# A change to a kernel

A Trainium2 kernel in raw Bass. Each change is traced through the code before it is run; then its result is given, and at the end why.

## The inputs

From the reference program:

~~~python
D_MODEL = 1024
BATCH = 1
SEQ = 1024
DEPTH = 1
HEAD_DIM = 64
RW_HEADS = 8
RW_WIDTH = RW_HEADS * HEAD_DIM
NSA_HEADS = 8
NSA_KV_HEADS = 2
NSA_GROUP = NSA_HEADS // NSA_KV_HEADS
NSA_WIDTH = NSA_HEADS * HEAD_DIM
NSA_KV_WIDTH = NSA_KV_HEADS * HEAD_DIM
MIX_WIDTH = RW_WIDTH + NSA_WIDTH
RW_DECAY_LORA = 64
RW_ICLR_LORA = 64
RW_GATE_LORA = 128
CMP_LEN = 32
CMP_STRIDE = 16
CMP_HIDDEN = 256
SEL_BLOCK = 64
SEL_TOPK = 8
SEL_Q_BLOCK = 64
WINDOW = 256
Q_BLOCK = 128
ROPE_THETA = 10000.0
N_EXPERTS = 32
TOP_K = 4
D_FF = 1024
SWIGLU_LIMIT = 7.0
SWIGLU_ALPHA = 1.702
MOE_ROW_BLOCK = 128
NORM_EPS = 1e-6
LNX_EPS = 64e-5
FORCE_SCORE = 1e6
NEG_INF = -1e30
IN_SPLITS = (RW_WIDTH, RW_WIDTH, RW_WIDTH, NSA_WIDTH, NSA_KV_WIDTH, NSA_KV_WIDTH, NSA_KV_WIDTH, NSA_KV_WIDTH, NSA_KV_WIDTH, NSA_KV_WIDTH, 3 * NSA_HEADS)
N_IN = 3 * RW_WIDTH + NSA_WIDTH + 6 * NSA_KV_WIDTH + 3 * NSA_HEADS
kernel_name = 'hybrid_rwkv7_nsa_moe'
~~~

The reference program's inputs, by name, type and shape:

~~~text
x: float32 [1, 1024, 1024]
ln1_g: float32 [1, 1024]
w_in: float32 [1, 1024, 2840]
rw_mu_rkv: float32 [1, 3, 512]
rw_mu_wag: float32 [1, 3, 1024]
rw_w0: float32 [1, 512]
rw_w1: float32 [1, 1024, 64]
rw_w2: float32 [1, 64, 512]
rw_a0: float32 [1, 512]
rw_a1: float32 [1, 1024, 64]
rw_a2: float32 [1, 64, 512]
rw_g1: float32 [1, 1024, 128]
rw_g2: float32 [1, 128, 512]
rw_k_k: float32 [1, 512]
rw_k_a: float32 [1, 512]
rw_r_k: float32 [1, 8, 64]
rw_lnx_g: float32 [1, 512]
rw_lnx_b: float32 [1, 512]
nsa_qn_g: float32 [1, 64]
nsa_kn_g: float32 [1, 3, 64]
nsa_pe: float32 [1, 2, 32, 64]
nsa_cmp_w1: float32 [1, 2, 32, 64, 256]
nsa_cmp_w2: float32 [1, 2, 256, 64]
w_out: float32 [1, 1024, 1024]
ln2_g: float32 [1, 1024]
moe_wr: float32 [1, 1024, 32]
moe_br: float32 [1, 32]
moe_w1: float32 [1, 32, 1024, 2048]
moe_b1: float32 [1, 32, 2048]
moe_w2: float32 [1, 32, 1024, 1024]
moe_b2: float32 [1, 32, 1024]
~~~

## The kernel

This version passes the check below. Parts that the changes do not touch are left out, as marked.

~~~python
import concourse.bass as bass
from concourse import mybir
from contextlib import ExitStack
import numpy as np
F32 = mybir.dt.float32
I32 = mybir.dt.int32
ALU = mybir.AluOpType
ACT = mybir.ActivationFunctionType
AX = mybir.AxisListType
P = 128
D = 1024
S = 1024
NT = S // P
DC = D // P
BANK = 512
EPS = 1e-6
N_EXP = 32
TOP_K = 4
# ... lines 19 to 31 left out
def sems(nc, ctx, names, prefix=""):
    names = names.split()
    return dict(zip(names, sem_list(nc, ctx, [prefix + n for n in names])))
def chained(eng, sem):
    count = [0]
    def link(ins):
        count[0] += 1
        ins.then_inc(sem, 1)
        eng.wait_ge(sem, count[0])
    return link
def route_phase(nc, T):
    with ExitStack() as ctx:
        sb = lambda n, s, dt=F32: ctx.enter_context(nc.sbuf_tensor(n, s, dt))
        pb = lambda n, s: ctx.enter_context(nc.psum_tensor(n, s, F32))
# ... lines 46 to 72 left out
        dst = sb("dst", [P, TOP_K, NT])
# ... lines 74 to 78 left out
        PO = pb("PO", [P, 2, D])
        PT = pb("PT", [P, 2, BANK])
        PL = pb("PL", [P, BANK])
        PC = pb("PC", [P, BANK])
        q = sems(nc, ctx, "r_ld_w r_ld_x r_ld_c r_po r_x2 r_ss r_ms r_sq r_h r_st_x r_st_ha r_st_hb r_st_x0 r_st_h0 r_tp r_hT r_lg "
# ... lines 84 to 104 left out
        def _(act):
# ... lines 106 to 109 left out
            for i in range(NT):
# ... lines 111 to 117 left out
                for g in range(2):
# ... lines 119 to 121 left out
                    nc.scalar.activation(hT[:, i % 2, 4 * g:4 * g + 4, :], PT[:, g, :].rearrange("p (a b) -> p a b", b=P),
                                         ACT.Copy).then_inc(q["r_hT"], 1)
# ... lines 124 to 126 left out
        def _(pe):
# ... lines 128 to 134 left out
                        last = nc.tensor.matmul(PO[:, i % 2, n * BANK:(n + 1) * BANK], T["yT"][:, k, i * P:(i + 1) * P],
                                                wout[:, k, n * BANK:(n + 1) * BANK], start=(k == 0), stop=(k == DC - 1))
                last.then_inc(q["r_po"], 1)
            def logits(i):
                pe.wait_ge(q["r_h"], i + 1)
                for g in range(2):
                    if i:
                        pe.wait_ge(q["r_hT"], 2 * (i - 1) + g + 1)
                    for c in range(4):
                        last = nc.tensor.transpose(PT[:, g, c * P:(c + 1) * P],
                                                   hrow[:, i % 2, (4 * g + c) * P:(4 * g + c + 1) * P], T["ident"][:, :])
# ... lines 146 to 171 left out
        def _(dve):
            link = chained(dve, q["r_dve"])
            dve.wait_ge(q["r_ld_c"], 16 * 5)
            for i in range(NT):
# ... lines 176 to 178 left out
                nc.vector.tensor_tensor(x2[:, i, :], PO[:, i % 2, :], x2[:, i, :], ALU.add).then_inc(q["r_x2"], 1)
# ... lines 180 to 225 left out
            for j in range(TOP_K):
                link(nc.vector.tensor_scalar(pick[:, :, :], rank[:, :, :], float(j), None, ALU.is_equal))
                link(nc.vector.tensor_tensor(poskf[:, :, :], pick[:, :, :], posf[:, :, :], ALU.mult))
                link(nc.vector.tensor_reduce(dst[:, j, :], poskf[:, :, :], AX.X, ALU.add))
# ... lines 230 to 233 left out
            nc.vector.tensor_copy(dsti[:, :, :], dst[:, :, :]).then_inc(q["r_ent"], 1)
# ... lines 235 to 263 left out
GROUP = 2 * P
WIDTHS = (128, 144, 160, 192, GROUP)
FC = D_FF // P
def expert_pass(nc, T, first):
    tag = "x1_" if first else "x2_"
    with ExitStack() as ctx:
        sb = lambda n, s, dt=F32: ctx.enter_context(nc.sbuf_tensor(tag + n, s, dt))
        pb = lambda n, s: ctx.enter_context(nc.psum_tensor(tag + n, s, F32))
# ... lines 272 to 282 left out
        yT = sb("yT", [P, DC, GROUP])
# ... lines 284 to 288 left out
        PT = pb("PT", [P, 2, BANK])
        q = sems(nc, ctx, "bias_in gathered0 gathered1 turned0 turned1 hT_copy hT_ready u_done u_used glu_ready sig_ready "
# ... lines 291 to 314 left out
        def groups(eng, body, before=None):
# ... lines 316 to 339 left out
        def _(sp):
            for j in range(6):
                sp.sem_inc(free[j], 1)
# ... lines 343 to 354 left out
            groups(sp, load)
            sp.wait_ge(q["bias_in"], 16)
        @block.tensor
        def _(pe):
            seconds = pe.alloc_register(tag + "pe_seconds")
            pe.reg_mov(seconds, 0)
            def turn(n, count, wait_back):
                if wait_back:
                    pe.wait_ge(q["back_used"], n if first else n + 1)
                pe.wait_ge(q["gathered0"], 16 * n + 16)
                for c in range(DC):
                    last = nc.tensor.transpose(PT[:, c // 4, (c % 4) * P:(c % 4 + 1) * P], hg[:, 0, c * P:(c + 1) * P],
                                               T["ident"][:, :])
                last.then_inc(q["turned0"], 1)
                def second():
                    pe.wait_ge(q["gathered1"], 16 * pe.snap(seconds) + 16)
                    pe.wait_ge(q["hT_copy"], n + 1)
                    for c in range(DC):
                        last = nc.tensor.transpose(PT[:, c // 4, (c % 4) * P:(c % 4 + 1) * P], hg[:, 1, c * P:(c + 1) * P],
                                                   T["ident"][:, :])
                    last.then_inc(q["turned1"], 1)
                    pe.reg_add(seconds, seconds, 1)
                if first:
                    with pe.If(count > P):
                        second()
                    with pe.Else():
                        pe.sem_inc(q["turned1"], 1)
                else:
                    second()
# ... lines 384 to 396 left out
            def down(n, N, ahead):
                def back(pair):
# ... lines 399 to 403 left out
                    for c in (2 * pair, 2 * pair + 1):
                        for g in range(2 if N > P else 1):
                            last = nc.tensor.transpose(PT[:, g, (c % 4) * P:(c % 4 + 1) * P], yT[:, c, g * P:(g + 1) * P],
                                                       T["ident"][:, :])
# ... lines 408 to 428 left out
            def group(n, e, j, count, ahead):
                if not first:
                    turn(n, count, True)
                pe.wait_ge(q["hT_ready"], n + 1)
                by_width(pe, count, lambda N: up(n, N, ahead))
                if ahead:
                    turn(n + 1, ahead[1](), True)
                by_width(pe, count, lambda N: down(n, N, ahead))
            groups(pe, group, lambda: turn(0, count_of(pe, 0), False))
        @block.scalar
        def _(act):
            def copy_turned(n, count):
                act.wait_ge(q["turned0"], n + 1)
                whole = PT[:, :, :].rearrange("p a (b c) -> p (a b) c", c=P)
                nc.scalar.activation(hT[:, :, 0:P], whole, ACT.Copy).then_inc(q["hT_copy"], 1)
                def second():
                    act.wait_ge(q["turned1"], n + 1)
                    nc.scalar.activation(hT[:, :, P:GROUP], whole, ACT.Copy).then_inc(q["hT_ready"], 1)
                if first:
                    with act.If(count > P):
                        second()
                    with act.Else():
                        act.wait_ge(q["hT_copy"], n + 1)
                        act.sem_inc(q["hT_ready"], 1)
# ... lines 453 to 458 left out
            def outputs(n, N):
                for pair in range(4):
                    act.wait_ge(q["y_done"], 4 * n + pair + 1)
                    for c in range(2):
                        f = 2 * pair + c
                        last = nc.scalar.activation(yT[:, f, 0:N], PY[:, pair % 2, c, 0:N], ACT.Identity,
# ... lines 465 to 474 left out
            groups(act, group, lambda: copy_turned(0, count_of(act, 0)))
        @block.vector
        def _(dve):
            seconds = dve.alloc_register(tag + "dve_seconds")
            dve.reg_mov(seconds, 0)
            dve.sem_inc(q["u_used"], 4)
            dve.sem_inc(q["back_used"], 1)
            dve.sem_inc(q["yT_ready"], 2)
            LINKS = 3 + 2 * FC
            nc.vector.memset(yT[:, :, :], 0.0).then_inc(q["init"], 1)
# ... lines 485 to 501 left out
            def finish(n, N):
                for half in range(2):
# ... lines 504 to 509 left out
                    for g in range(2 if N > P else 1):
                        last = nc.vector.tensor_scalar(ysb[:, g, cols], PT[:, g, :], gate[:, g:g + 1], None, ALU.mult)
# ... lines 512 to 514 left out
            def group(n, e, j, count, ahead):
# ... lines 516 to 521 left out
                dve.sem_inc(q["held"], 1)
# ... lines 523 to 526 left out
            groups(dve, group)
        @block.gpsimd
        def _(pool):
# ... lines 530 to 535 left out
            def hold(sem, value):
                pool.wait_ge(sem, value)
                pool.sem_inc(q["held"], 1)
# ... lines 539 to 592 left out
            groups(pool, group, lambda: fetch(0, 0, 0, count_of(pool, 0), 3))
            hold(q["scat0"], 16)
            hold(q["scat1"], 16 * pool.snap(seconds_out) + 16)
HD = 64
# ... lines 597 to 604 left out
def norm_phase(nc, T):
    with ExitStack() as ctx:
        sb = lambda n, s, dt=F32: ctx.enter_context(nc.sbuf_tensor(n, s, dt))
# ... lines 608 to 611 left out
        PT = ctx.enter_context(nc.psum_tensor("n_PT", [P, 4, BANK], F32))
        q = sems(nc, ctx, "n_c n_ss n_ms n_sq n_rs n_xn n_tp n_ev_a n_ev_d")
# ... lines 614 to 616 left out
        def _(sp):
            for i in range(NT):
                sp.dma_start(xt[:, i, :], T["x"][0, i * P:(i + 1) * P, :]).then_inc(loaded[i], 16)
            sp.dma_start(T["ident"][:, :], T["c_ident"]).then_inc(q["n_c"], 16)
            sp.dma_start(g1[:, :], T["ln1_cols"]).then_inc(q["n_c"], 16)
        @block.scalar
        def _(act):
# ... lines 624 to 631 left out
            for u in range(1, 2 * DC, 2):
                act.wait_ge(q["n_tp"], u + 1)
                c, half = u // 2, u % 2
                nc.scalar.activation(T["xnT"][:, c, 1 + half * BANK:1 + (half + 1) * BANK], PT[:, u % 4, :], ACT.Copy,
                                     scale=g1[:, c:c + 1]).then_inc(q["n_ev_a"], 1)
        @block.vector
        def _(dve):
# ... lines 639 to 647 left out
            for u in range(0, 2 * DC, 2):
                dve.wait_ge(q["n_tp"], u + 1)
                c = u // 2
                nc.vector.tensor_scalar(T["xnT"][:, c, 1:1 + BANK], PT[:, u % 4, :], g1[:, c:c + 1], None,
                                        ALU.mult).then_inc(q["n_ev_d"], 1)
        @block.tensor
        def _(pe):
            pe.wait_ge(q["n_c"], 32)
            for u in range(2 * DC):
# ... lines 657 to 660 left out
                for t in range(4):
                    i = 4 * half + t
                    last = nc.tensor.transpose(PT[:, u % 4, t * P:(t + 1) * P], xt[:, i, c * P:(c + 1) * P], T["ident"][:, :])
                last.then_inc(q["n_tp"], 1)
def nsa_project_phase(nc, T, N):
    with ExitStack() as ctx:
        sb = lambda n, s, dt=F32: ctx.enter_context(nc.sbuf_tensor(n, s, dt))
        pb = lambda n, s: ctx.enter_context(nc.psum_tensor(n, s, F32))
        W = sb("p_W", [P, DC, NSA_COLS])
        heads = sb("p_heads", [P, 2, HEADS12, HD])
# ... lines 671 to 680 left out
        PT = pb("p_PT", [P, 4, BANK])
        q = sems(nc, ctx, "p_w p_c p_mm p_eva p_evd p_sum p_sq p_dve p_n p_r p_tp p_out p_gate p_gl")
# ... lines 683 to 695 left out
        def _(pe):
            def project(i):
# ... lines 698 to 702 left out
                for n, (a, b) in enumerate(bounds):
# ... lines 704 to 707 left out
            def transposes(i):
# ... lines 709 to 715 left out
                for p in range(4):
                    nc.tensor.transpose(PT[:, 0, p * P:(p + 1) * P],
                                        heads[:, s, 2 * p:2 * p + 2, :].rearrange("p a b -> p (a b)"), T["ident"][:, :])
                    nc.tensor.transpose(PT[:, 1, p * P:(p + 1) * P],
                                        rot[:, s, 2 * p:2 * p + 2, :].rearrange("p a b -> p (a b)"), T["ident"][:, :])
                    nc.tensor.transpose(PT[:, 2, p * P:(p + 1) * P], twice(rotk[:, s, p, :, :]), T["ident"][:, :])
                    last = nc.tensor.transpose(PT[:, 3, p * P:(p + 1) * P],
                                               twice(cmp_in[:, s, p, :, :]), T["ident"][:, :])
# ... lines 724 to 730 left out
        def _(act):
            for i in range(NT):
# ... lines 733 to 736 left out
                for c in range(2):
                    nc.scalar.activation(cmp_in[:, s, :, c, :], PP[:, 1, 0:256].rearrange("p (a b) -> p a b", b=HD), ACT.Copy)
                nc.scalar.activation(heads[:, s, 8:10, :].rearrange("p a b -> p (a b)"), PP[:, 1, 256:384], ACT.Copy)
                nc.scalar.activation(heads[:, s, 10:12, :].rearrange("p a b -> p (a b)"), PP[:, 2, 0:128], ACT.Copy)
                nc.scalar.activation(N["vs"][:, i, :], PP[:, 1, 384:512], ACT.Copy)
                nc.scalar.activation(N["vw"][:, i, :], PP[:, 2, 128:256], ACT.Copy)
                nc.scalar.activation(N["gates"][:, i, :], PP[:, 2, 256:280], ACT.Copy).then_inc(q["p_eva"], 1)
# ... lines 744 to 747 left out
                view = lambda g: PT[:, g, :].rearrange("p (a b) -> p a b", b=P)
                nc.scalar.activation(N["qT"][:, :, tok], view(0), ACT.Copy).then_inc(q["p_out"], 1)
                nc.scalar.activation(N["qrT"][:, :, tok], view(1), ACT.Copy).then_inc(q["p_out"], 1)
                nc.scalar.activation(N["kT"][:, :, tok], view(2), ACT.Copy).then_inc(q["p_out"], 1)
                nc.scalar.activation(N["cT"][0:HD, :, 1 + i * P:1 + (i + 1) * P], PT[0:HD, 3, :].rearrange("p (a b) -> p a b", b=P),
                                     ACT.Copy).then_inc(q["p_out"], 1)
                nc.scalar.activation(N["cT"][HD:P, :, i * P:(i + 1) * P], PT[HD:P, 3, :].rearrange("p (a b) -> p a b", b=P),
                                     ACT.Copy).then_inc(q["p_out"], 1)
# ... lines 756 to 758 left out
        def _(dve):
            link = chained(dve, q["p_dve"])
            dve.wait_ge(q["p_c"], 16 * 5)
            for i in range(NT):
                s = i % 2
                H = heads[:, s, :, :]
# ... lines 765 to 767 left out
                nc.vector.tensor_copy(heads[:, s, 0:8, :].rearrange("p a b -> p (a b)"), PP[:, 0, :]).then_inc(q["p_evd"], 1)
# ... lines 769 to 776 left out
                for j, (a, b) in enumerate(((0, QH), (QH, QH + 2), (QH + 2, HEADS12))):
# ... lines 778 to 785 left out
                R = rot[:, s, :, :]
# ... lines 787 to 795 left out
def compress_phase(nc, T, N):
    with ExitStack() as ctx:
        sb = lambda n, s, dt=F32: ctx.enter_context(nc.sbuf_tensor(n, s, dt))
        pb = lambda n, s: ctx.enter_context(nc.psum_tensor(n, s, F32))
# ... lines 800 to 812 left out
        PO = pb("c_PO", [P, BANK])
        PT = pb("c_PT", [P, BANK])
        q = sems(nc, ctx, "c_w c_pet c_pete c_b c_be c_h c_g c_o c_v c_ms c_sq c_k c_kt c_dve")
# ... lines 816 to 824 left out
        def _(pe):
            pe.wait_ge(q["c_w"], 16 * 6)
            nc.tensor.transpose(PT[:, 0:32], pe_rows[:, :], T["ident"][0:32, 0:32]).then_inc(q["c_pet"], 1)
# ... lines 828 to 845 left out
            for i in range(2):
                for h in range(2):
                    u = 2 * i + h
                    for f in range(2):
                        last = nc.tensor.matmul(PO[0:N_CMP, u * HD:(u + 1) * HD],
# ... lines 851 to 854 left out
            for h in range(2):
                last = nc.tensor.transpose(PT[:, BANK // 2 + h * N_CMP:BANK // 2 + (h + 1) * N_CMP],
                                           kc2[:, h, :, :].rearrange("p a b -> p (a b)"), T["ident"][0:N_CMP, 0:N_CMP])
# ... lines 858 to 868 left out
        def _(dve):
            link = chained(dve, q["c_dve"])
            dve.wait_ge(q["c_pet"], 1)
            nc.vector.tensor_copy(peT[:, :], PT[:, 0:32]).then_inc(q["c_pete"], 1)
# ... lines 873 to 875 left out
            link(nc.vector.tensor_copy(kc[:, :, :], PO[0:N_CMP, 0:2 * HD].rearrange("p (a b) -> p a b", b=HD)))
            nc.vector.tensor_copy(N["vcmp"][:, :, :], PO[0:N_CMP, 2 * HD:4 * HD].rearrange("p (a b) -> p a b", b=HD))
# ... lines 878 to 888 left out
            nc.vector.tensor_copy(N["kcT"][:, :, :], PT[:, BANK // 2:BANK // 2 + 2 * N_CMP].rearrange("p (a b) -> p a b", b=N_CMP))
def attention_phase(nc, T, N):
    KW = S + 3 * P
    with ExitStack() as ctx:
        sb = lambda n, s, dt=F32: ctx.enter_context(nc.sbuf_tensor(n, s, dt))
        pb = lambda n, s: ctx.enter_context(nc.psum_tensor(n, s, F32))
# ... lines 895 to 899 left out
        lower16 = sb("a_lower", [P, 16, 16])
        sc = sb("a_sc", [P, 4, N_CMP])
        pc = sb("a_pc", [P, 4, N_CMP])
        pcT = sb("a_pcT", [N_CMP, 4, P])
        small = sb("a_small", [P, 4, 4])
        ps = sb("a_ps", [P, 65])
        imp = sb("a_imp", [P, 16])
        c1 = sb("a_c1", [P, 16, 16])
# ... lines 908 to 927 stand in the diff
        def banks_of(i):
            tiles = [(j, S * 0 + j) for j in range(i + 1)]
            wins = [j for j in range(max(0, i - 2), i + 1)]
            cols = [("s", j, j * P) for j, _ in tiles] + [("w", j, S + (j - i + 2) * P) for j in wins]
            return [cols[a:a + 4] for a in range(0, len(cols), 4)]
        heads = [(i, kv, g) for i, kv in steps for g in range(4)]
        group_base = {}
        n = 0
        for u, (i, kv, g) in enumerate(heads):
            group_base[u] = n
            n += len(banks_of(i))
        @block.sync
        def _(sp):
            for dst, src in ((cmask, T["c_cmask"]), (cpen, T["c_cpen"]), (free16, T["c_free"]), (force16, T["c_force"])):
                sp.dma_start(dst[:, :, :], src.rearrange("(t p) n -> p t n", p=P)).then_inc(q["a_c"], 16)
            sp.dma_start(wpen[:, :], T["c_wpen"]).then_inc(q["a_c"], 16)
            sp.dma_start(lower16[:, :, :].rearrange("p a b -> p (a b)"), T["c_lower16"].broadcast_to([P, 256])).then_inc(q["a_c"], 16)
        @block.tensor
        def _(pe):
            def cmp_scores(s):
# ... lines 948 to 953 stand in the diff
                    if g == 1:
                        last.then_inc(q["a_half"], 1)
                        pe.wait_ge(q["a_half"], s + 1)
# ... lines 957 to 968 stand in the diff
                                            start=True, stop=True)
                last.then_inc(q["a_co"], 1)
            def scores(u):
                i, kv, g = heads[u]
                h = 4 * kv + g
                r = slice(HD * (h % 2), HD * (h % 2) + HD)
                if u:
                    pe.wait_ge(q["a_sd"], u)
                lhs = N["qrT"][r, h // 2, i * P:(i + 1) * P]
                for b in range(0, (i + 1) * P, BANK):
                    n = min(BANK, (i + 1) * P - b)
                    nc.tensor.matmul(PSel[:, b // BANK, 0:n], lhs, N["kT"][r, kv, b:b + n], start=True, stop=True)
                lo = max(0, i - 2)
# ... lines 982 to 1049 stand in the diff
                lo = S + (max(0, i - 2) - i + 2) * P
                nc.scalar.activation(Sc[:, b, lo:KW], Sc[:, b, lo:KW], ACT.Exp, bias=nm[:, b, 1:2],
# ... lines 1052 to 1084 stand in the diff
                nc.vector.scalar_tensor_tensor(out=sc[:, :, :], in0=view, scalar=SCALE,
                                               in1=cpen[:, i, None, :].broadcast_to([P, 4, N_CMP]),
                                               op0=ALU.mult, op1=ALU.add).then_inc(q["a_csd"], 1)
# ... lines 1088 to 1094 stand in the diff
                link(nc.vector.tensor_scalar(small[:, 2, :], small[:, 2, :], 1e-30, None, ALU.max))
                link(nc.vector.reciprocal(small[:, 3, :], small[:, 2, :]))
                nc.vector.tensor_tensor(pc[:, :, :], sc[:, :, :], small[:, 3, :, None].broadcast_to([P, 4, N_CMP]),
                                        ALU.mult).then_inc(q["a_cp"], 1)
                dve.wait_ge(q["a_cp"], s + 1)
            def select(s):
                i, kv = steps[s]
                keys = (i + 1) * P
                causal = wpen[:, 2 * P:3 * P]
# ... lines 1104 to 1113 left out
                    link(nc.vector.tensor_tensor(c1[:, :, :], other, own, ALU.is_gt))
                    link(nc.vector.tensor_tensor(c2[:, :, :], other, own, ALU.is_equal))
                    link(nc.vector.tensor_tensor(c2[:, :, :], c2[:, :, :], lower16[:, :, :], ALU.mult))
                    link(nc.vector.tensor_tensor(c1[:, :, :], c1[:, :, :], c2[:, :, :], ALU.add))
                    link(nc.vector.tensor_reduce(bpen[:, :], c1[:, :, :], AX.X, ALU.add))
                    link(nc.vector.tensor_scalar(bpen[:, :], bpen[:, :], 7.5, NEG, ALU.is_gt, ALU.mult))
                nb = keys // HD
                link(nc.vector.tensor_copy(pen[:, 0:keys].rearrange("p (a b) -> p a b", b=HD),
                                           bpen[:, 0:nb, None].broadcast_to([P, nb, HD])))
# ... lines 1123 to 1129 stand in the diff
                nc.vector.scalar_tensor_tensor(
                    out=Sc[:, b, 0:keys], in0=PSel[:, 0:2, :].rearrange("p a b -> p (a b)")[:, 0:keys], scalar=SCALE,
                    in1=pen[:, 0:keys], op0=ALU.mult, op1=ALU.add)
                nc.vector.scalar_tensor_tensor(out=Sc[:, b, S + lo:KW], in0=PSel[:, 2, lo:3 * P], scalar=SCALE,
                                               in1=wpen[:, lo:3 * P], op0=ALU.mult, op1=ALU.add).then_inc(q["a_sd"], 1)
                dve.wait_ge(q["a_sd"], u + 1)
# ... lines 1136 to 1154 stand in the diff
                link(nc.vector.tensor_tensor(gsc[:, b, :], rd[:, b, :], N["gates"][:, i, 3 * h + 1:3 * h + 3], ALU.mult))
                dve.wait_ge(q["a_po"], u + 1)
                link(nc.vector.scalar_tensor_tensor(out=o, in0=PO[:, 0:HD], scalar=gsc[:, b, 0:1], in1=o,
                                                    op0=ALU.mult, op1=ALU.add))
                nc.vector.scalar_tensor_tensor(out=o, in0=PO[:, HD:2 * HD], scalar=gsc[:, b, 1:2], in1=o,
                                               op0=ALU.mult, op1=ALU.add).then_inc(q["a_pod"], 1)
                dve.wait_ge(q["a_pod"], u + 1)
            def cmp_combine(s):
                i, kv = steps[s]
                dve.wait_ge(q["a_co"], s + 1)
                if i >= 2 and kv == 0:
                    dve.wait_ge(q["a_oT"], i - 1)
                for g in range(4):
# ... lines 1168 to 1199 stand in the diff
CH = 64
NCH = S // CH
LEVELS = 5
LNX_EPS = 64e-5
E_HALF = float(np.exp(-0.5))
(MU_R, MU_K, MU_V, W0, A0, K_K, K_A, R_K) = range(8)
def lora_phase(nc, T, R):
    with ExitStack() as ctx:
        sb = lambda n, s, dt=F32: ctx.enter_context(nc.sbuf_tensor(n, s, dt))
# ... lines 1209 to 1212 left out
        q = sems(nc, ctx, "l_ld l_d l_m")
# ... lines 1214 to 1251 left out
        def _(act):
# ... lines 1253 to 1255 left out
            nc.scalar.activation(R["hwa"][64:P, :], hid[64:P, :], ACT.Copy)
            act.wait_ge(q["l_m"], 2)
            nc.scalar.activation(R["hg"][:, :], PH[:, 2:4, :].rearrange("p a b -> p (a b)"), ACT.Sigmoid)
def features_phase(nc, T, R, F, p):
    with ExitStack() as ctx:
        sb = lambda n, s, dt=F32: ctx.enter_context(nc.sbuf_tensor(f"f{p}_{n}", s, dt))
# ... lines 1262 to 1272 left out
        q = sems(nc, ctx, "ld mm ev sq ss nrm za sga dec d z", f"f{p}_")
        block = ctx.enter_context(nc.Block())
        col = lambda j: R["cols"][:, p, j:j + 1]
# ... lines 1276 to 1284 left out
        def _(pe):
# ... lines 1286 to 1292 left out
            for j, bank in ((1, 2), (0, 3), (2, 0)):
# ... lines 1294 to 1299 left out
                last.then_inc(q["mm"], 1)
# ... lines 1301 to 1305 left out
        def _(act):
            act.wait_ge(q["za"], 1)
            nc.scalar.activation(dec[:, :], wide(0), ACT.Sigmoid, bias=col(W0)).then_inc(q["sga"], 1)
            nc.scalar.activation(a[:, :], wide(1), ACT.Sigmoid, bias=col(A0)).then_inc(q["sga"], 1)
            act.wait_ge(q["sga"], 2)
            nc.scalar.activation(dec[:, :], dec[:, :], ACT.Exp, scale=-E_HALF).then_inc(q["dec"], 1)
            for m, (j, bank) in enumerate(((1, 2), (0, 3), (2, 0))):
                act.wait_ge(q["mm"], m + 1)
                if m == 0:
                    act.wait_ge(q["z"], 1)
                nc.scalar.activation(raw[:, j, 1:S + 1], wide(bank), ACT.Copy).then_inc(q["ev"], 1)
# ... lines 1317 to 1319 left out
        def _(dve):
# ... lines 1321 to 1330 left out
            def mixed(j, m):
                dve.wait_ge(q["ev"], m)
                link(nc.vector.tensor_scalar(mix[:, j, :], raw[:, j, 0:S], col(j), None, ALU.mult))
# ... lines 1334 to 1340 left out
            link(nc.vector.tensor_scalar(kk[:, :], k, col(K_K), None, ALU.mult))
            nc.vector.tensor_tensor(tmp[:, :], kk[:, :], kk[:, :], ALU.mult).then_inc(q["sq"], 1)
            mixed(0, 2)
            link(nc.vector.tensor_scalar(F["bonus"][:, :], a[:, :], col(K_A), om(K_A), ALU.mult, ALU.add))
            link(nc.vector.tensor_tensor(k, k, F["bonus"][:, :], ALU.mult))
            link(nc.vector.scalar_tensor_tensor(out=F["bonus"][:, :], in0=r, scalar=col(R_K), in1=k, op0=ALU.mult, op1=ALU.mult))
# ... lines 1347 to 1363 left out
def chunks_phase(nc, T, R, F, p):
    with ExitStack() as ctx:
        sb = lambda n, s, dt=F32: ctx.enter_context(nc.sbuf_tensor(f"k{p}_{n}", s, dt))
        pb = lambda n, s: ctx.enter_context(nc.psum_tensor(f"k{p}_{n}", s, F32))
# ... lines 1368 to 1376 left out
        PT = pb("PT", [P, BANK])
# ... lines 1378 to 1380 left out
        q = sems(nc, ctx, "tt te s m lm d0 p pe dd dm d lv lve w we q qe y ye dtr", f"k{p}_")
# ... lines 1382 to 1387 left out
        def _(pe):
            for b in range(B):
                for t in range(2):
# ... lines 1391 to 1393 left out
                    for j, src in enumerate((F["ar"][:, 0, tok], F["be"][:, tok], F["ke"][:, tok], F["v"][:, tok])):
                        last = nc.tensor.transpose(PT[:, j * P:(j + 1) * P], src, T["ident"][:, :])
# ... lines 1396 to 1399 left out
                for u, (t, hh) in enumerate(units):
# ... lines 1401 to 1406 left out
                for u in range(4):
                    last = nc.tensor.transpose(PD[:, u * P:(u + 1) * P], Dt[:, u, :], T["ident"][:, :])
# ... lines 1409 to 1425 left out
                for u, (t, hh) in enumerate(units):
# ... lines 1427 to 1431 left out
                for u, (t, hh) in enumerate(units):
# ... lines 1433 to 1438 left out
                for u, (t, hh) in enumerate(units):
# ... lines 1440 to 1442 left out
                    last = nc.tensor.matmul(o, T["ident"][:, rows(hh)], F["ar"][:, 1, tok], start=False, stop=True)
                last.then_inc(q["q"], 1)
                for c in range(2):
                    half = rows(c)
                    for u, (t, hh) in enumerate(units):
# ... lines 1448 to 1451 left out
                        nc.tensor.matmul(g, T["ident"][:, rows(hh)], F["dc"][:, chunk, :], start=False, stop=True)
# ... lines 1453 to 1456 left out
                for u, (t, hh) in enumerate(units):
# ... lines 1458 to 1462 left out
        def _(act):
            for b in range(B):
                for t in range(2):
# ... lines 1466 to 1468 left out
                    nc.scalar.activation(F["vt"][:, 2 * b + t, :], PT[:, 3 * P:4 * P], ACT.Copy)
                    nc.scalar.activation(tk[:, t, :, :], quad(PT[:, :]), ACT.Copy).then_inc(q["te"], 1)
                for l in range(LEVELS):
                    act.wait_ge(q["p"], LEVELS * b + l + 1)
                    nc.scalar.activation(Ps[:, :, :], quad(PP[:, :]), ACT.Copy).then_inc(q["pe"], 1)
                act.wait_ge(q["lv"], b + 1)
                nc.scalar.activation(LV[:, :, :], PS[:, 0, 0:4 * CH].rearrange("p (a b) -> p a b", b=CH), ACT.Copy
                                     ).then_inc(q["lve"], 1)
                act.wait_ge(q["w"], b + 1)
                nc.scalar.activation(WZ[:, :, :, :].rearrange("p a b c -> p (a b c)"), PS[:, 1, :], ACT.Copy
                                     ).then_inc(q["we"], 1)
                act.wait_ge(q["q"], 3 * b + 1)
                nc.scalar.activation(F["qt"][:, 2 * b:2 * b + 2, :, :].rearrange("p a b c -> p (a b) c"),
                                     quad(PS[0:CH, 2, :]), ACT.Copy).then_inc(q["qe"], 1)
                for c in range(2):
                    act.wait_ge(q["q"], 3 * b + 2 + c)
                    nc.scalar.activation(F["gh"][:, 2 * b:2 * b + 2, c, :].rearrange("p a b -> p a b"),
                                         PS[0:CH, 3 if c else 0, :].rearrange("p (a b) -> p a b", a=2), ACT.Copy
                                         ).then_inc(q["qe"], 1)
        @block.vector
        def _(dve):
            link = chained(dve, q["d"])
            for b in range(B):
# ... lines 1492 to 1497 left out
                nc.vector.tensor_tensor(Dt[:, :, :], Dt[:, :, :], T["ident"][:, None, :].broadcast_to([P, 4, P]),
# ... lines 1499 to 1521 left out
def state_phase(nc, T, R, F, p):
    with ExitStack() as ctx:
        sb = lambda n, s, dt=F32: ctx.enter_context(nc.sbuf_tensor(f"s{p}_{n}", s, dt))
        pb = lambda n, s: ctx.enter_context(nc.psum_tensor(f"s{p}_{n}", s, F32))
# ... lines 1526 to 1535 left out
        q = sems(nc, ctx, "st add g y d vs vq yd yt ge", f"s{p}_")
# ... lines 1537 to 1539 left out
        def _(pe):
# ... lines 1541 to 1547 left out
            for c in range(NCH):
# ... lines 1549 to 1556 left out
                for hh in range(2):
                    col = (i % 4) * P + hh * CH
                    last = nc.tensor.matmul(PY[half * CH:(half + 1) * CH, i // 4, col:col + CH],
# ... lines 1560 to 1564 left out
            for g in range(2):
                pe.wait_ge(q["yd"], 1)
                for t in range(4):
                    i = 4 * g + t
                    last = nc.tensor.transpose(PY[:, g, t * P:(t + 1) * P], F["y"][:, i, :, :].rearrange("p a b -> p (a b)"),
                                               T["ident"][:, :])
                last.then_inc(q["yt"], 1)
        @block.vector
        def _(dve):
# ... lines 1574 to 1581 left out
            flat = F["y"][:, :, :, :].rearrange("p a b c -> p a (b c)")
# ... lines 1583 to 1591 left out
            nc.vector.tensor_scalar(var[:, :, :], var[:, :, :], 1.0 / CH, LNX_EPS, ALU.mult, ALU.add).then_inc(q["vs"], 1)
# ... lines 1593 to 1598 left out
            link(nc.vector.tensor_tensor(flat, flat, R["lng"][:, None, ch].broadcast_to([P, NT, P]), ALU.mult))
            link(nc.vector.tensor_tensor(flat, flat, R["lnb"][:, None, ch].broadcast_to([P, NT, P]), ALU.add))
            link(nc.vector.tensor_tensor(flat, flat, tmp[:, :, :], ALU.add))
            dve.wait_ge(q["ge"], 1)
            nc.vector.tensor_tensor(flat, flat, gs[:, :, :], ALU.mult).then_inc(q["yd"], 1)
        @block.scalar
        def _(act):
            act.wait_ge(q["g"], 1)
            nc.scalar.activation(gs[:, :, :].rearrange("p a b -> p (a b)"), PG[:, :, :].rearrange("p a b -> p (a b)"),
                                 ACT.Copy).then_inc(q["ge"], 1)
            act.wait_ge(q["vs"], 1)
            nc.scalar.activation(var[:, :, :], var[:, :, :], ACT.Sqrt).then_inc(q["vq"], 1)
            for g in range(2):
                act.wait_ge(q["yt"], g + 1)
                nc.scalar.activation(T["yT"][:, p, g * BANK:(g + 1) * BANK], PY[:, g, :], ACT.Copy)
def rwkv(nc, T):
    with ExitStack() as ctx:
        sb = lambda n, s, dt=F32: ctx.enter_context(nc.sbuf_tensor(n, s, dt))
        R = {}
# ... lines 1618 to 1629 left out
        F = {}
# ... lines 1631 to 1650 left out
def hybrid_layer_kernel(nc, arrays):
    T = dict(arrays)
    T["h_rows"] = nc.dram_tensor("h_rows", [S + PAD_ROWS, D], F32).ap()
    T["token_list"] = nc.dram_tensor("token_list", [P, N_SLOTS, 2], I32).ap()
    with ExitStack() as ctx:
        sb = lambda n, s, dt=F32: ctx.enter_context(nc.sbuf_tensor(n, s, dt))
        T["ident"] = sb("ident", [P, P])
        T["slots"] = sb("slots", [P, N_SLOTS, 2], I32)
        T["counts"] = sb("counts", [1, N_EXP], I32)
        with ExitStack() as mixers:
            T["yT"] = mixers.enter_context(nc.sbuf_tensor("yT", [P, DC, S], F32))
            with ExitStack() as normed:
                T["xnT"] = normed.enter_context(nc.sbuf_tensor("xnT", [P, DC, S + 1], F32))
                norm_phase(nc, T)
                with ExitStack() as attention:
                    sa = lambda n, s: attention.enter_context(nc.sbuf_tensor(n, s, F32))
                    N = dict(vs=sa("vs", [P, NT, P]), vw=sa("vw", [P, NT, P]), gates=sa("gates", [P, NT, 3 * QH]),
# ... lines 1668 to 1678 left out
def _constants():
# ... lines 1680 to 1692 left out
    row, col = np.arange(P)[:, None], np.arange(P)[None, :]
    c["c_wpen"] = np.concatenate([np.where(col > row, 0, NEG), np.zeros((P, P)), np.where(col <= row, 0, NEG)], 1).astype(f32)
# ... lines 1695 to 1700 left out
    same = lambda n: (row // n) == (col // n)
    masks = [same(CH) & (row < col), same(CH) & (row <= col)] * 2
    for n in (1, 2, 4, 8, 16, 32):
        masks.append(same(2 * n) & ((col // n) % 2 == 1) & ((row // n) % 2 == 0))
# ... lines 1705 to 1719 left out
def kernel(**inputs):
# ... lines 1721 to 1725 left out
    for name, a in sent.items():
        a = np.ascontiguousarray(a)
        arrays[f"in_{name}"] = a
        aps[name] = nc.dram_tensor(f"in_{name}", a.shape, mybir.dt.from_np(a.dtype), kind="ExternalInput").ap()
    aps["out"] = nc.dram_tensor("out_rows", (S + PAD_ROWS, D), F32, kind="ExternalOutput").ap()
# ... lines 1731 to 1733 left out
~~~

## The check

Each version is built for the chip and then run in the instruction-level simulator with its race detector on. The run must end, and the outputs must be finite and agree with the reference within bounds. A version can fail by a data race, a semaphore race, a deadlock, NaN or inf, wrong values, a read of memory that it has not written, or a refusal by the build. The simulator fills memory that was never written with NaN and refuses most reads of bytes that still belong to an earlier tile.

## Change 1, to the kernel above

~~~diff
--- before.py
+++ after.py
@@ -908,20 +908,20 @@
         c2 = sb("a_c2", [P, 16, 16])
         bpen = sb("a_bpen", [P, 16])
         pen = sb("a_pen", [P, S])
-        Sc = sb("a_S", [P, 2, KW])
+        Sc = sb("a_S", [P, 3, KW])
         pT = sb("a_pT", [P, 2, 11, P])
-        mm = sb("a_mm", [P, 2, 2])
-        nm = sb("a_nm", [P, 2, 2])
-        dn = sb("a_dn", [P, 2, 2])
-        rd = sb("a_rd", [P, 2, 2])
+        mm = sb("a_mm", [P, 3, 2])
+        nm = sb("a_nm", [P, 3, 2])
+        dn = sb("a_dn", [P, 3, 2])
+        rd = sb("a_rd", [P, 3, 2])
         oN = sb("a_oN", [P, 2, QH, HD])
-        gsc = sb("a_gsc", [P, 2, 2])
+        gsc = sb("a_gsc", [P, 3, 2])
         PSel = pb("a_PSel", [P, 3, BANK])
         PC = pb("a_PC", [P, BANK])
         PT = pb("a_PT", [P, 2, BANK])
         POc = pb("a_POc", [P, BANK])
         PO = pb("a_PO", [P, BANK])
-        q = sems(nc, ctx, "a_c a_cs a_csd a_cm a_ce a_cp a_ct a_cte a_co a_pen a_sp a_sd a_m a_e a_tp a_te a_tea a_ted a_po "
+        q = sems(nc, ctx, "a_c a_cs a_csd a_cm a_ce a_cp a_ct a_cte a_co a_cod a_sp a_sd a_m a_e a_tp a_te a_po "
                           "a_pod a_od a_oT a_oTe a_dve a_half")
         block = ctx.enter_context(nc.Block())
         steps = [(i, kv) for i in range(NT) for kv in range(2)]
@@ -948,6 +948,7 @@
                 i, kv = steps[s]
                 if s:
                     pe.wait_ge(q["a_csd"], s)
+                    pe.wait_ge(q["a_cod"], s)
                 for g in (0, 2, 1, 3):
                     h = 4 * kv + g
                     r = slice(HD * (h % 2), HD * (h % 2) + HD)
@@ -957,12 +958,17 @@
                     last = nc.tensor.matmul(PC[:, g * HD:g * HD + N_CMP], N["qT"][r, h // 2, i * P:(i + 1) * P],
                                             N["kcT"][r, kv, :], start=True, stop=True)
                 last.then_inc(q["a_cs"], 1)
-            def cmp_out(s):
+            def cmp_turn(s):
                 i, kv = steps[s]
                 pe.wait_ge(q["a_cp"], s + 1)
+                turned = i - 1 if kv == 0 else i
+                if turned > 0:
+                    pe.wait_ge(q["a_oTe"], turned)
                 for g in range(4):
                     last = nc.tensor.transpose(POc[0:N_CMP, g * P:(g + 1) * P], pc[:, g, :], T["ident"][:, :])
                 last.then_inc(q["a_ct"], 1)
+            def cmp_out(s):
+                i, kv = steps[s]
                 pe.wait_ge(q["a_cte"], s + 1)
                 for g in range(4):
                     last = nc.tensor.matmul(PC[:, 256 + g * HD:256 + (g + 1) * HD], pcT[:, g, :], N["vcmp"][:, kv, :],
@@ -982,68 +988,80 @@
                 last = nc.tensor.matmul(PSel[:, 2, (lo - i + 2) * P:3 * P], lhs, N["kT"][r, 2 + kv, lo * P:(i + 1) * P],
                                         start=True, stop=True)
                 last.then_inc(q["a_sp"], 1)
-            def out(u):
+            def turn(u, n):
                 i, kv, g = heads[u]
-                groups = banks_of(i)
-                pe.wait_ge(q["a_e"], 2 * u + 2)
-                def turn(n):
-                    at = group_base[u] + n
-                    if at >= 2:
-                        pe.wait_ge(q["a_tea"] if at % 2 else q["a_ted"], (at - 2) // 2 + 1)
-                    for c, (_, _, col) in enumerate(groups[n]):
-                        last = nc.tensor.transpose(PT[:, at % 2, c * P:(c + 1) * P], Sc[:, u % 2, col:col + P], T["ident"][:, :])
-                    last.then_inc(q["a_tp"], 1)
-                for n in range(len(groups)):
-                    turn(n)
-                if u:
-                    pe.wait_ge(q["a_pod"], u)
-                total = group_base[u] + len(groups)
-                pe.wait_ge(q["a_tea"], total // 2)
-                pe.wait_ge(q["a_ted"], (total + 1) // 2)
-                flat = [x for grp in groups for x in grp]
-                for kind, dst in (("s", 0), ("w", HD)):
-                    mine = [(c, j) for c, (k, j, _) in enumerate(flat) if k == kind]
-                    for m, (c, j) in enumerate(mine):
-                        V = N["vs"] if kind == "s" else N["vw"]
-                        last = nc.tensor.matmul(PO[:, dst:dst + HD], pT[:, u % 2, c, :], V[:, j, kv * HD:(kv + 1) * HD],
-                                                start=(m == 0), stop=(m == len(mine) - 1))
-                last.then_inc(q["a_po"], 1)
+                at = group_base[u] + n
+                if n == 0:
+                    pe.wait_ge(q["a_e"], 2 * u + 2)
+                if at >= 2:
+                    pe.wait_ge(q["a_te"], at - 1)
+                for c, (_, _, col) in enumerate(banks_of(i)[n]):
+                    last = nc.tensor.transpose(PT[:, at % 2, c * P:(c + 1) * P], Sc[:, u % 3, col:col + P], T["ident"][:, :])
+                last.then_inc(q["a_tp"], 1)
+            def values(u, kind):
+                i, kv, g = heads[u]
+                if kind == "s":
+                    if u:
+                        pe.wait_ge(q["a_pod"], u)
+                    pe.wait_ge(q["a_te"], group_base[u] + len(banks_of(i)))
+                flat = [x for grp in banks_of(i) for x in grp]
+                V, dst = (N["vs"], 0) if kind == "s" else (N["vw"], HD)
+                mine = [(c, j) for c, (k, j, _) in enumerate(flat) if k == kind]
+                for m, (c, j) in enumerate(mine):
+                    last = nc.tensor.matmul(PO[:, dst:dst + HD], pT[:, u % 2, c, :], V[:, j, kv * HD:(kv + 1) * HD],
+                                            start=(m == 0), stop=(m == len(mine) - 1))
+                if kind == "w":
+                    last.then_inc(q["a_po"], 1)
             def turn_out(i):
                 pe.wait_ge(q["a_od"], i + 1)
+                pe.wait_ge(q["a_cte"], min(2 * i + 3, len(steps)) - 1)
                 for p in range(4):
                     last = nc.tensor.transpose(POc[:, p * P:(p + 1) * P],
                                                oN[:, i % 2, 2 * p:2 * p + 2, :].rearrange("p a b -> p (a b)"), T["ident"][:, :])
                 last.then_inc(q["a_oT"], 1)
             cmp_scores(0)
+            cmp_turn(0)
             cmp_out(0)
-            scores(0)
-            for s, (i, kv) in enumerate(steps):
-                for g in range(4):
-                    u = 4 * s + g
-                    if g == 2 and s + 1 < len(steps):
+            for u in range(-2, len(heads)):
+                if u + 2 < len(heads):
+                    scores(u + 2)
+                groups = len(banks_of(heads[u + 1][0])) if -1 <= u + 1 < len(heads) and u + 1 >= 0 else 0
+                for n in range(min(2, groups)):
+                    turn(u + 1, n)
+                if u >= 0:
+                    i, kv, g = heads[u]
+                    s = u // 4
+                    more = s + 1 < len(steps)
+                    if g == 0 and more:
                         cmp_scores(s + 1)
-                    if g == 3 and s + 1 < len(steps):
-                        if s % 2 == 0 and i:
-                            pe.wait_ge(q["a_oTe"], i)
+                    if g == 2 and more:
+                        cmp_turn(s + 1)
+                    values(u, "s")
+                for n in range(2, groups):
+                    turn(u + 1, n)
+                if u >= 0:
+                    if g == 3 and more:
                         cmp_out(s + 1)
-                    if u + 1 < len(heads):
-                        scores(u + 1)
-                    out(u)
-                if kv == 1:
-                    turn_out(i)
+                    values(u, "w")
+                    if g == 0 and kv == 0 and i:
+                        turn_out(i - 1)
+            turn_out(NT - 1)
         @block.scalar
         def _(act):
             def cmp_exp(s):
+                act.wait_ge(q["a_cm"], s + 1)
                 for g in range(4):
-                    act.wait_ge(q["a_cm"], s + 1)
                     last = nc.scalar.activation(sc[:, g, :], sc[:, g, :], ACT.Exp, bias=small[:, 1, g:g + 1])
                 last.then_inc(q["a_ce"], 1)
+            def cmp_evac(s):
                 act.wait_ge(q["a_ct"], s + 1)
+                if s:
+                    act.wait_ge(q["a_co"], s)
                 nc.scalar.activation(pcT[:, :, :], POc[0:N_CMP, :].rearrange("p (a b) -> p a b", b=P),
                                      ACT.Copy).then_inc(q["a_cte"], 1)
             def exps(u):
                 i, kv, g = heads[u]
-                b = u % 2
+                b = u % 3
                 act.wait_ge(q["a_m"], u + 1)
                 nc.scalar.activation(Sc[:, b, 0:(i + 1) * P], Sc[:, b, 0:(i + 1) * P], ACT.Exp, bias=nm[:, b, 0:1],
                                      accum_out=dn[:, b, 0:1]).then_inc(q["a_e"], 1)
@@ -1052,33 +1070,42 @@
                                      accum_out=dn[:, b, 1:2]).then_inc(q["a_e"], 1)
             def evacs(u):
                 i, kv, g = heads[u]
+                if u >= 2:
+                    act.wait_ge(q["a_po"], u - 1)
                 for n, grp in enumerate(banks_of(i)):
                     at = group_base[u] + n
-                    if at % 2:
-                        act.wait_ge(q["a_tp"], at + 1)
-                        nc.scalar.activation(pT[:, u % 2, 4 * n:4 * n + len(grp), :],
-                                             PT[:, at % 2, 0:len(grp) * P].rearrange("p (a b) -> p a b", b=P),
-                                             ACT.Copy).then_inc(q["a_tea"], 1)
+                    act.wait_ge(q["a_tp"], at + 1)
+                    nc.scalar.activation(pT[:, u % 2, 4 * n:4 * n + len(grp), :],
+                                         PT[:, at % 2, 0:len(grp) * P].rearrange("p (a b) -> p a b", b=P),
+                                         ACT.Copy).then_inc(q["a_te"], 1)
+            def out_evac(i):
+                act.wait_ge(q["a_oT"], i + 1)
+                nc.scalar.activation(T["yT"][:, 4:8, i * P:(i + 1) * P], POc[:, :].rearrange("p (a b) -> p a b", b=P),
+                                     ACT.Copy).then_inc(q["a_oTe"], 1)
             cmp_exp(0)
-            exps(0)
-            for s, (i, kv) in enumerate(steps):
-                for g in range(4):
-                    u = 4 * s + g
-                    if g == 3 and s + 1 < len(steps):
+            cmp_evac(0)
+            for u in range(-2, len(heads)):
+                if 0 <= u + 1 < len(heads):
+                    evacs(u + 1)
+                if u >= 0:
+                    i, kv, g = heads[u]
+                    s = u // 4
+                    if g == 2 and s + 1 < len(steps):
+                        cmp_evac(s + 1)
+                if u + 2 < len(heads):
+                    exps(u + 2)
+                if u >= 0:
+                    if g == 1 and s + 1 < len(steps):
                         cmp_exp(s + 1)
-                    evacs(u)
-                    if u + 1 < len(heads):
-                        exps(u + 1)
-                if kv == 1:
-                    act.wait_ge(q["a_oT"], i + 1)
-                    nc.scalar.activation(T["yT"][:, 4:8, i * P:(i + 1) * P], POc[:, :].rearrange("p (a b) -> p a b", b=P),
-                                         ACT.Copy).then_inc(q["a_oTe"], 1)
+                    if g == 0 and kv == 0 and i:
+                        out_evac(i - 1)
+            out_evac(NT - 1)
         @block.vector
         def _(dve):
             link = chained(dve, q["a_dve"])
             dve.wait_ge(q["a_c"], 16 * 6)
             link(nc.vector.memset(ps[:, :], 0.0))
-            def cmp_softmax(s):
+            def cmp_masked(s):
                 i, kv = steps[s]
                 dve.wait_ge(q["a_cs"], s + 1)
                 view = PC[:, 0:4 * HD].rearrange("p (a b) -> p a b", b=HD)[:, :, 0:N_CMP]
@@ -1088,7 +1115,11 @@
                 dve.wait_ge(q["a_csd"], s + 1)
                 link(nc.vector.tensor_reduce(small[:, 0, :], sc[:, :, :], AX.X, ALU.max))
                 nc.vector.tensor_scalar(small[:, 1, :], small[:, 0, :], -1.0, None, ALU.mult).then_inc(q["a_cm"], 1)
+            def cmp_norm(s):
+                i, kv = steps[s]
                 dve.wait_ge(q["a_ce"], s + 1)
+                if s:
+                    dve.wait_ge(q["a_ct"], s)
                 link(nc.vector.tensor_tensor(sc[:, :, :], sc[:, :, :], cmask[:, i, None, :].broadcast_to([P, 4, N_CMP]),
                                              ALU.mult))
                 link(nc.vector.tensor_reduce(small[:, 2, :], sc[:, :, :], AX.X, ALU.add))
@@ -1123,7 +1154,7 @@
                 link(nc.vector.tensor_tensor(pen[:, i * P:keys], pen[:, i * P:keys], causal, ALU.add))
             def masked(u):
                 i, kv, g = heads[u]
-                b = u % 2
+                b = u % 3
                 keys = (i + 1) * P
                 lo = (max(0, i - 2) - i + 2) * P
                 dve.wait_ge(q["a_sp"], u + 1)
@@ -1136,19 +1167,10 @@
                 nc.vector.tensor_reduce(mm[:, b, 0:1], Sc[:, b, 0:keys], AX.X, ALU.max)
                 link(nc.vector.tensor_reduce(mm[:, b, 1:2], Sc[:, b, S + lo:KW], AX.X, ALU.max))
                 nc.vector.tensor_scalar(nm[:, b, :], mm[:, b, :], -1.0, None, ALU.mult).then_inc(q["a_m"], 1)
-            def evacs(u):
-                i, kv, g = heads[u]
-                for n, grp in enumerate(banks_of(i)):
-                    at = group_base[u] + n
-                    if at % 2 == 0:
-                        dve.wait_ge(q["a_tp"], at + 1)
-                        nc.vector.tensor_copy(pT[:, u % 2, 4 * n:4 * n + len(grp), :],
-                                              PT[:, at % 2, 0:len(grp) * P].rearrange("p (a b) -> p a b", b=P)
-                                              ).then_inc(q["a_ted"], 1)
             def combine(u):
                 i, kv, g = heads[u]
                 h = 4 * kv + g
-                b = u % 2
+                b = u % 3
                 o = oN[:, i % 2, h, :]
                 dve.wait_ge(q["a_e"], 2 * u + 2)
                 link(nc.vector.reciprocal(rd[:, b, :], dn[:, b, :]))
@@ -1168,32 +1190,29 @@
                     h = 4 * kv + g
                     last = nc.vector.tensor_scalar(oN[:, i % 2, h, :], PC[:, 256 + g * HD:256 + (g + 1) * HD],
                                                    N["gates"][:, i, 3 * h:3 * h + 1], None, ALU.mult)
-                link(last)
-            cmp_softmax(0)
+                last.then_inc(q["a_cod"], 1)
+                dve.wait_ge(q["a_cod"], s + 1)
+            cmp_masked(0)
+            cmp_norm(0)
             select(0)
             cmp_combine(0)
-            masked(0)
-            for s, (i, kv) in enumerate(steps):
-                for g in range(4):
-                    u = 4 * s + g
-                    if g == 3 and s + 1 < len(steps):
-                        cmp_softmax(s + 1)
+            for u in range(-2, len(heads)):
+                if u + 2 < len(heads):
+                    masked(u + 2)
+                if u >= 0:
+                    i, kv, g = heads[u]
+                    s = u // 4
+                    more = s + 1 < len(steps)
+                    combine(u)
+                    if g == 0 and more:
+                        cmp_masked(s + 1)
+                    if g == 1 and more:
+                        cmp_norm(s + 1)
                         select(s + 1)
-                    if g < 3:
-                        masked(u + 1)
-                        evacs(u)
-                        combine(u)
-                    else:
-                        if s + 1 < len(steps):
-                            masked(u + 1)
-                            evacs(u)
-                            combine(u)
-                            cmp_combine(s + 1)
-                        else:
-                            evacs(u)
-                            combine(u)
-                if kv == 1:
-                    dve.sem_inc(q["a_od"], 1)
+                    if g == 3 and more:
+                        cmp_combine(s + 1)
+                    if g == 3 and kv == 1:
+                        dve.sem_inc(q["a_od"], 1)
 HD = 64
 RW = 512
 PAIRS = 4
~~~

### Trace

1. The diff, hunk by hunk.
 - Buffers: `Sc`, `mm`, `nm`, `dn`, `rd`, `gsc` go from 2 to 3 slots. Semaphores `a_pen`, `a_tea`, `a_ted` go; `a_cod` comes.
 - PE: `cmp_scores` also waits `a_cod >= s`. `cmp_out` is split into `cmp_turn` (waits `a_cp`, `a_oTe`) and `cmp_out` (waits `a_cte`). `out` is split into `turn(u, n)` and `values(u, kind)`. `turn_out` waits `a_cte`. The loop now runs u from -2.
 - ACT: `cmp_exp` is split from `cmp_evac`; `evacs` takes every bank; `out_evac` is new.
 - DVE: `cmp_softmax` is split into `cmp_masked` and `cmp_norm`; `evacs` goes; the loop is new.

2. Space. `Sc` grows by KW = 1408 floats, 5632 bytes per partition; the small tiles grow by 40 bytes in all. The total cannot be formed because other tiles are in left-out lines. PSUM: PSel 3 banks, PC 1, PT 2, POc 1, PO 1 = 8, unchanged.

3. Prologue. PE: `cmp_scores(0)`, `cmp_turn(0)` (waits `a_cp` 1; turned = -1, no wait), `cmp_out(0)` (waits `a_cte` 1). ACT: `cmp_exp(0)` waits `a_cm` 1, `cmp_evac(0)` waits `a_ct` 1. DVE: `cmp_masked(0)`, `cmp_norm(0)` waits `a_ce` 1, `select(0)`, `cmp_combine(0)` waits `a_co` 1. In `cmp_scores`, the visible `a_half` wait covers the row-half switch. All of this runs in order.

4. First trips. u=-2: PE scores(0), groups 0 since u+1 = -1. DVE masked(0). ACT exps(0). u=-1: PE scores(1) waits `a_sd` 1, then groups = 1 for i=0 (2 columns, one bank): turn(0,0) waits `a_e` 2. ACT evacs(0) waits `a_tp` 1, then exps(1) waits `a_m` 2, given by DVE masked(1). u=0: PE scores(2), turn(1,0) waits `a_e` 4, which ACT gave in u=-1. Then `cmp_scores(1)` waits `a_csd` 1 and `a_cod` 1, both from the prologue. values(0,"s") waits `a_te` 1; values(0,"w") raises `a_po` to 1. No stall.

5. Is there a cycle in a middle trip, u = 4s+g?
 - PE order at u: scores(u+2) [a_sd u+2, from masked(u+1) in DVE trip u-1], turns 0 and 1 of u+1 [a_e from exps(u+1), ACT trip u-1], compression work, values(u,"s") [a_pod u, from combine(u-1); a_te for u, from evacs(u), ACT trip u-1], turns 2.. of u+1 [a_te at-1, from ACT evacs(u+1) in ACT trip u], values "w".
 - ACT at u: evacs(u+1) [a_po u, from values(u-1) in PE trip u-1; a_tp of u+1]. The evacs need PE to pass through values(u,"s") and, at g=2, `cmp_turn(s+1)` before turns 2...
 - `cmp_turn(s+1)` waits `a_cp >= s+2`, from DVE `cmp_norm(s+1)` in trip g=1, which needs `a_ce` s+2 from ACT `cmp_exp(s+1)` in trip g=1, after exps(u+2) of that trip. DVE reaches it after combine(4s+1), which needs `a_po` of 4s+1 from PE trip 4s+1. All precede PE trip g=2.
 - ACT `cmp_exp(s+1)` needs `a_cm` s+2 from DVE `cmp_masked(s+1)` at g=0, after combine(4s), `a_po` 4s+1 from PE trip 4s; and `a_cs` from PE trip 4s. Earlier again.
 - ACT at g=2: evacs(u+1), then `cmp_evac(s+1)` waits `a_ct` s+2, given in PE trip g=2, and `a_co` s+1, older. evacs at g=2 needs PE's late turns after values(u,"s"), which needs only `a_pod` u and the previous trip's evacs. Open.
 - PE at g=3: `cmp_out(s+1)` waits `a_cte` s+2, from ACT trip g=2. DVE at g=3: combine(u) waits `a_po` u+1, raised by values "w" after `cmp_out`; then `cmp_combine(s+1)` waits `a_co`. No cycle.

6. `turn_out(i-1)` at g=0, kv=0, u=8i. It waits `a_od >= i`, which DVE gives at trip 8i-1 after combine(8i-1) and `cmp_combine(2i)`. It also waits `a_cte >= min(2(i-1)+3,16)-1 = 2i`; `cmp_turn(2i)` ran at PE trip 8i-2, and its evacuation would make `a_cte` 2i+1. The bound must cover transposes for steps 0..2i, hence 2i+1.

7. Check step 6's count. `turn_out(i)` has min(2i+3,16)-1; i replaced by i-1 gives 2i+1-1 = 2i. So the wait covers evacuations of steps 0..2i-1, while `cmp_turn(2i)` wrote POc and is read by `cmp_evac(2i)`, whose count is 2i+1. Does another PE wait close it? `cmp_out(2i)` in PE trip 8i-1 waits `a_cte >= s+1 = 2i+1`, and it stands before `turn_out(i-1)` on the same queue. So POc is evacuated. For the tail, `turn_out(7)` waits min(17,16)-1 = 15, and `cmp_out(15)` waited 16 at PE trip 59. Closed.

8. POc the other way: `cmp_turn(2i+1)` at trip 8i+2 (kv=1, turned = i) waits `a_oTe >= i`, given by `out_evac(i-1)` on ACT at the end of trip 8i. ACT trip 8i must not need later PE work: `out_evac` waits `a_oT` i from PE trip 8i. `cmp_turn(2i)` (kv=0, turned = i-1) at trip 8i-2 waits `a_oTe` i-1. The latest output turn is then i-2, count i-1. Exact.

9. PC is one bank, with scores in columns 0-255 and outputs in 256-511. `cmp_scores(s+1)` at PE trip 4s waits `a_cod >= s+1`, from `cmp_combine(s)` at DVE trip 4s-1, so the DVE read of outputs is over. DVE's read in `cmp_masked(s+1)` of columns 0-255 is followed by `a_csd`. `cmp_out(s+1)` writes the same bank at PE trip 4s+3; it waits `a_cte` s+2, which follows `a_ct`, `a_cp`, `cmp_norm`, thus `cmp_masked`. No bank conflict. Start flags clear bits only, and every matmul here is a single start-and-stop group, so no partial sum is lost.

10. PT and pT. `turn` of at waits `a_te >= at-1`, so bank at%2 of at-2 is read out. ACT reads at while PE writes at+1 in the other bank. evacs(u+1) writes slot (u+1)%2 after `a_po >= u`, i.e. values(u-1) done: `if u >= 2: wait a_po u-1` for evacs(u) covers values(u-2). values(u,"w") reads pT of u under the `a_te` wait of "s". Meanwhile turns 2.. write PT only.

11. `Sc` slot (u+2)%3 was last used by u-1. masked(u+2) on DVE writes it in trip u; readers on the other engines are turns(u-1) on PE, and exps(u-1) on ACT. DVE's combine(u-1) in trip u-1 waited `a_po` u, raised after values(u-1,"w"), after all turns of u-1. Closed. `nm`, `mm`, `dn`, slot u%3: combine(u-1) reads `dn` before masked(u+2); exps(u+2) overwrites `dn` only after `a_m` u+3, after masked. `rd`, `gsc` are DVE alone, with linked steps.
 PSel: scores(u+2) waits `a_sd` u+2, masked(u+1) read out. PO: values(u,"s") waits `a_pod` u.

12. `sc`, `small`, `pc`, `pcT`, `pen`. `cmp_masked(s+1)` writes `sc` on DVE after `cmp_norm(s)`, whose `a_cp` wait ended it; ACT's `cmp_exp(s)` was covered by `a_ce`. `pc` is rewritten by `cmp_norm(s+1)` after `a_ct >= s+1`, transposes of s done. `pcT` is rewritten after `a_co` s+1 (`cmp_evac(s+1)` waits `a_co >= s+1`).
 `pen` needs care: `select(s+1)` runs at DVE trip 4s+1, and masked(u+2) for heads of step s are u+2 <= 4s+3, so masked(4s+3) runs at the start of DVE trip 4s+1, before the select. masked(4s+4) runs at trip 4s+2, after. Right values.

13. oN slots. `cmp_combine(s+1)` for row tile i writes slot i%2 at DVE trip 4s+3, before step s+1's combines. It waits `a_oT >= i-1` when i >= 2 and kv == 0, meaning `turn_out(i-2)`, at PE trip 8(i-1), long before trip 8i-1. The combines of step s and `cmp_combine(s+1)` write different slots or heads. `a_od` follows combine's `a_pod` wait, so its increment comes after landing; `cmp_combine` now waits `a_cod` before it. That increment sits on the last of four DVE multiplies, as the old `link(last)` did.

14. Single-producer counts. `a_te` comes from ACT alone, in order, with one wait per bank; `a_cod`, `a_od` from DVE alone. `a_co` has PE as only producer. The tail: u=63 gives groups 0 because u+1 = 64 is out of range, `values(63)` waits `a_te` for the full total, and ACT `evacs(63)` ran at trip 62. DVE ends with `a_od` 8, `turn_out(7)`, `out_evac(7)`.
 Late turns when the groups are 3 (i=7: 8+3 = 11 columns): the third waits `a_te` of its bank two back, given by ACT evacs(u+1), needing `a_po` u, from values(u-1). No cycle.

15. Weighing. The ACT reads of `sc` and `Sc`, and the moved POc sharing, are each ordered. The riskiest is POc between `cmp_turn(2i)` and `turn_out(i-1)`, where the printed `a_cte` wait is one short and `pe.wait_ge(q["a_cte"], s + 1)` in `cmp_out` closes it. The remaining unknown is the SBUF total. The forecast is a pass.

Verdict before the run: it passes the check (chance of passing: 84 in 100).

### Result

The version passed the check.

## Why change 1 passed

A near version deadlocked:

~~~text
DeadlockException: Deadlock detected!
simulate(): machine quiescent with 15 timeline(s) still parked — deadlock:
  Core 0: PE waits for ACT, ACT waits for PE.
  The program has branches, so an instruction said to be still to come may never run.
  Core 0: PE is stuck at I-1444 (Matmult, kernel.py:969): a_oTe (Sem120) is 0 and must be >= 1. ACT I-3203 (Activation, kernel.py:1084) would add 1, but comes 12 instructions after I-3185, where ACT is stuck; 7 more instructions would add to it.
[cut]
~~~

From that version to this one:

~~~diff
--- before.py
+++ after.py
@@ -962,8 +962,7 @@
                 i, kv = steps[s]
                 pe.wait_ge(q["a_cp"], s + 1)
-                if kv == 0 and i >= 2:
-                    pe.wait_ge(q["a_oTe"], i - 1)
-                elif i:
-                    pe.wait_ge(q["a_oTe"], i)
+                turned = i - 1 if kv == 0 else i
+                if turned > 0:
+                    pe.wait_ge(q["a_oTe"], turned)
                 for g in range(4):
                     last = nc.tensor.transpose(POc[0:N_CMP, g * P:(g + 1) * P], pc[:, g, :], T["ident"][:, :])
~~~

The riskiest place is the shared `POc` bank. `cmp_turn(s)` may overwrite it only after `out_evac` has read the last output turn, yet must not wait for an output turn that comes later on the same PE queue.

`cmp_turn(2i)` runs at trip 8i-2. `turn_out(i-1)` runs at trip 8i, because of `if g == 0 and kv == 0 and i:`. So at kv=0 only i-1 output turns can have been evacuated, and at kv=1 (trip 8i+2) i of them. `turned = i - 1 if kv == 0 else i` with `if turned > 0:` asks for exactly those.

The near version differs only there. Its `elif i:` also catches kv=0, i=1, so `cmp_turn(2)` at trip 6 waits `a_oTe >= 1`, although `turn_out(0)` stands at trip 8. The message agrees: PE is stuck at a Matmult with `a_oTe` 0, needing 1, and the ACT instruction that would add it comes 12 instructions after the one where ACT is stuck. That one is likely `cmp_evac(2)` waiting for `a_ct`; the printed part does not name it.

The deciding rule comes from the code and the message: a wait must not need an increment that depends on later work of the same queue. In the other direction, `cmp_out(2i)` waits `a_cte >= 2i+1` before `turn_out(i-1)`.

On a chip. No chip run of this version is shown, and a pass in the simulator leaves that open.

The trace in hindsight. Steps 7 and 8 decided it: step 7 closes `POc` before `turn_out`, and step 8 counts the `a_oTe` waits as exact for kv=0 and kv=1. Step 6 leaves the `a_cte` bound one short, and step 7 resolves it with `cmp_out`'s wait. Step 8 did not run i=1 by hand, the trip on which the near version deadlocked; its formula gives turned = 0 there, so no wait. Step 2 could not form the SBUF total because of left-out lines; the pass shows that the build accepts it.

To carry over. When two uses of one PSUM bank are re-staggered in a software pipeline, list for each wait which increments can exist at that trip, including the first trips (here kv=0, i=1), and check that none depends on later work of the waiting queue.
